# A change to a kernel

A Trainium2 kernel in Tile for eight cores. Each change is traced through the code before it is run; then its result is given, and at the end why.

## The inputs

From the reference program:

~~~python
D_MODEL = 2048
BATCH = 1
SEQ = 256
DEPTH = 2
CHUNK = 64
D_MIX = D_MODEL
SSD_HEAD_DIM = 64
SSD_INNER = D_MIX // 2
SSD_HEADS = SSD_INNER // SSD_HEAD_DIM
SSD_GROUPS = 2
SSD_STATE = 128
SSD_CONV = 4
ATT_HEAD_DIM = 64
ATT_HEADS = (D_MIX // 4) // ATT_HEAD_DIM
ATT_KV_HEADS = 2
WINDOW = 128
WIN_CHUNKS = WINDOW // CHUNK
POOL_DIM = D_MIX // 4
POOL_WINDOWS = (2, 4, 8, 16)
POOL_GROUPS = len(POOL_WINDOWS)
POOL_GROUP_DIM = POOL_DIM // POOL_GROUPS
D_FF = 5632
FFN_CONV = 3
EPS = 1e-6
Z_COLS = SSD_INNER
XBC_COLS = SSD_INNER + 2 * SSD_GROUPS * SSD_STATE
DT_COLS = SSD_HEADS
Q_COLS = ATT_HEADS * ATT_HEAD_DIM
KV_COLS = ATT_KV_HEADS * ATT_HEAD_DIM
IN_COLS = Z_COLS + XBC_COLS + DT_COLS + Q_COLS + 2 * KV_COLS + POOL_DIM
MIX_OUT = SSD_INNER + Q_COLS + POOL_DIM
kernel_name = "hybrid_ssd_swa_pool_sandwich"
_drawn_inputs = setup_float32
def setup_float32(seed: int = 0) -> dict:
    key = jax.random.key(0)
    ks = jax.random.split(key, 24)
    f32 = jnp.float32
    nrm = lambda k, shape, sc: jax.random.normal(k, shape, f32) * sc
    dt0 = jnp.exp(jax.random.uniform(ks[5], (DEPTH, SSD_HEADS), f32, np.log(1e-3), np.log(1e-1)))
    return {
        "x": jax.random.normal(ks[0], (BATCH, SEQ, D_MODEL), f32),
        "norm_mix_pre": 1.0 + nrm(ks[1], (DEPTH, D_MODEL), 0.05),
        "w_in": nrm(ks[2], (DEPTH, D_MODEL, IN_COLS), D_MODEL ** -0.5),
        "conv_w": nrm(ks[3], (DEPTH, SSD_CONV, XBC_COLS), SSD_CONV ** -0.5),
        "conv_b": nrm(ks[4], (DEPTH, XBC_COLS), 0.01),
        "dt_bias": dt0 + jnp.log(-jnp.expm1(-dt0)),
        "a_log": jnp.log(jax.random.uniform(ks[6], (DEPTH, SSD_HEADS), f32, 1.0, 16.0)),
        "d_skip": 1.0 + nrm(ks[7], (DEPTH, SSD_HEADS), 0.1),
        "ssd_norm": 1.0 + nrm(ks[8], (DEPTH, SSD_INNER), 0.05),
        "attn_sinks": nrm(ks[9], (DEPTH, ATT_HEADS), 1.0),
        "pool_w": nrm(ks[10], (DEPTH, POOL_GROUPS, POOL_GROUP_DIM, POOL_GROUP_DIM), POOL_GROUP_DIM ** -0.5),
        "pool_scale": 1.0 + nrm(ks[11], (DEPTH, POOL_DIM), 0.1),
        "w_out": nrm(ks[12], (DEPTH, MIX_OUT, D_MODEL), MIX_OUT ** -0.5),
        "norm_mix_post": 1.0 + nrm(ks[13], (DEPTH, D_MODEL), 0.05),
        "norm_ffn_pre": 1.0 + nrm(ks[14], (DEPTH, D_MODEL), 0.05),
        "ffn_up": nrm(ks[15], (DEPTH, D_MODEL, 2 * D_FF), D_MODEL ** -0.5),
        "ffn_conv_w": nrm(ks[16], (DEPTH, FFN_CONV, 2 * D_FF), FFN_CONV ** -0.5),
        "ffn_conv_b": nrm(ks[17], (DEPTH, 2 * D_FF), 0.01),
        "ffn_down": nrm(ks[18], (DEPTH, D_FF, D_MODEL), D_FF ** -0.5),
        "norm_ffn_post": 1.0 + nrm(ks[19], (DEPTH, D_MODEL), 0.05),
    }
def setup_float32(seed=0):
    import zlib
    import numpy as np
    out = dict(_drawn_inputs(seed))
    spreads = {}
    factors = {'conv_b': 4.257, 'attn_sinks': 4.812, 'ffn_conv_b': 4.865}
    for name, (base, spread) in spreads.items():
        noise = np.random.default_rng([zlib.crc32(name.encode()), seed]).standard_normal(out[name].shape)
        drawn = base * np.exp(spread * noise) if base else spread * noise
        out[name] = __import__('jax').numpy.asarray(drawn.astype(out[name].dtype))
    for name, factor in factors.items():
        out[name] = (out[name] * factor).astype(out[name].dtype)
    return out
def setup_inputs():
    return {k: jnp.asarray(v).astype(jnp.bfloat16) for k, v in setup_float32(0).items()}
~~~

## The kernel

This version passes the check below. Parts that the changes do not touch are left out, as marked.

~~~python
import numpy as np
import ml_dtypes
import concourse.bass as bass
from concourse import mybir
BF = mybir.dt.bfloat16
F32 = mybir.dt.float32
I32 = mybir.dt.int32
ALU = mybir.AluOpType
ACTF = mybir.ActivationFunctionType
AX = mybir.AxisListType
NC8 = 8
KT = 16
HT = 128
OT = 16
NEG = -1.0e30
EPS = 1e-6
ALL8 = ("core_a", "core_b", "hbm")
def input_shard_spec():
    return {
        "ffn_down": (None, ALL8, None),
# ... lines 21 to 28 left out
def _tables():
# ... lines 30 to 32 left out
    negm = np.where(p[:, None] <= p[None, :], 0.0, NEG).astype(np.float32)
    cf = np.concatenate([ident, tri, np.ones((128, 128), np.float32), negm], axis=1)
    cb = np.concatenate([ident, np.ones((128, 128), np.float32)], axis=1).astype(ml_dtypes.bfloat16)
    pf = np.zeros((8, 128, 384 + 128), np.float32)
    pb = np.zeros((8, 128, 384), np.float32)
    for c in range(8):
        slope = 2.0 ** (-8.0 * (c + 1) / 8.0)
        for T in range(2):
# ... lines 41 to 46 left out
            if T == 0:
                pf[c, :, 0:128] = b
            else:
                pf[c, :, 128:384] = b
        r = np.arange(8)
        pf[c, 0:8, 384:512] = (r // 4 == c // 4)[:, None].astype(np.float32)
# ... lines 53 to 56 left out
        P = np.where((s <= t) & (s > t - win), 1.0 / cnt, 0.0) - (s == t)
        pb[c, :, 0:128] = P[0:128, 0:128]
        pb[c, :, 128:256] = P[0:128, 128:256]
        pb[c, :, 256:384] = P[128:256, 128:256]
    return cf, cb, pf, pb.astype(ml_dtypes.bfloat16)
def kernel(tc, ins, outs):
# ... lines 63 to 71 left out
    ga = nc.s_assert_within(pida >> 2, 0, 1, skip_runtime_bounds_check_because="partition_id is below 8")
    gg = nc.s_assert_within(pidg >> 2, 0, 1, skip_runtime_bounds_check_because="partition_id is below 8")
    gs = nc.s_assert_within(pid >> 2, 0, 1, skip_runtime_bounds_check_because="partition_id is below 8")
    gh = nc.s_assert_within(pid >> 1, 0, 3, skip_runtime_bounds_check_because="partition_id is below 8")
    V, S, T_, G = nc.vector, nc.scalar, nc.tensor, nc.gpsimd
    from contextlib import ExitStack
    es = ExitStack()
    with es:
        cpool = es.enter_context(tc.sbuf_pool(name="const", bufs=1))
        wpool = es.enter_context(tc.sbuf_pool(name="wts", bufs=1))
        xp = es.enter_context(tc.sbuf_pool(name="xchg", bufs=1))
        sp = es.enter_context(tc.sbuf_pool(name="work", bufs=2))
        st = es.enter_context(tc.sbuf_pool(name="stat", bufs=2))
        pmm = es.enter_context(tc.psum_pool(name="pmm", bufs=4))
        psm = es.enter_context(tc.psum_pool(name="psm", bufs=4))
        def mm_tile(dt=F32, shape=(128, 512)):
# ... lines 88 to 93 stand in the diff
        cf = cpool.tile([128, 512], F32, name="cf")
        pf = cpool.tile([128, 512], F32, name="pf")
        pb = cpool.tile([128, 384], BF, name="pb")
        rN = cpool.tile([128, 128], BF, name="rN")
        r2 = cpool.tile([64, 128], BF, name="r2")
        rF = sp.tile([8, 1408], BF, name="rF", tag="so")
        srow = cpool.tile([1, 16], BF, name="srow")
# ... lines 101 to 108 stand in the diff
        norms = ("norm_mix_pre", "norm_mix_post", "norm_ffn_pre", "norm_ffn_post")
        cw = ins["conv_w"].rearrange("l t c -> (l t) c")
        offs_a = (pida * 128, ga * 128 + 1024, ga * 128 + 1280)
        offs_g = (pidg * 128, gg * 128 + 1024, gg * 128 + 1280)
        def nrow(D, i):
            D(rN[32 * i:32 * i + 32, :], ins[norms[i]].rearrange("l (k p) -> (l k) p", p=128))
        nrow(DA, 0)
        for j in range(3):
            DA(r2[8 * j:8 * j + 8, :], cw[:, bass.ds(offs_a[j], 128)])
        DA(cf[:], cf_d[:])
        for j in range(3):
            DG(r2[24 + 2 * j:26 + 2 * j, :], ins["conv_b"][:, bass.ds(offs_g[j], 128)])
        for i in range(1, 4):
            nrow(DG, i)
        DG(r2[30:32, :], ins["ssd_norm"][:, :])
        DG(r2[32:34, 64:128], ins["pool_scale"][:, :])
        for i, (nm, n) in enumerate((("dt_bias", 4), ("a_log", 4), ("d_skip", 4), ("attn_sinks", 2))):
            DG(srow[0:1, 4 * i:4 * i + n], ins[nm].rearrange("l h -> (l h)").unsqueeze(0))
        DG(pf[:], pf_d[bass.ds(pidg, 1), :, :].rearrange("o p f -> (o p) f"))
        DG(pb[:], pb_d[bass.ds(pidg, 1), :, :].rearrange("o p f -> (o p) f"))
        for h in range(2):
            DG(xo[OT * h:OT * h + OT, :], ins["x"][0, bass.ds(pidg * OT + h * HT, OT), :])
        FFC = ((0, 0, 704), (704, 5632 + 640, 64), (768, 5632, 640))
        fw = ins["ffn_conv_w"].rearrange("l t c -> (l t) c")
        for d0, s0, n in FFC:
            DG(rF[0:6, d0:d0 + n], fw[:, bass.ds(pidg * 704 + s0, n)])
            DG(rF[6:8, d0:d0 + n], ins["ffn_conv_b"][:, bass.ds(pidg * 704 + s0, n)])
        Wl = []
        bulk = []
        def wdma(dst, src, depth):
            i = nc.sync.dma_start(dst, src)
            if depth and len(bulk) >= depth:
# ... lines 141 to 148 stand in the diff
                t = dst if dst is not None else wpool.tile([128, KT, n], BF, name=f"w_{name}", tag=f"w_{name}")
                st_ = KT // parts
                for i in range(parts):
                    wdma(t[:, i * st_:(i + 1) * st_, c0:c0 + n], win[:, i * st_:(i + 1) * st_, bass.ds(off, n)], dep)
                return t
            g = gs
            W["x"] = col("x", pid * 128 + 1024, 128)
            if l == 0:
                nc.sync.dma_start(xt[1][:], ins["x"][0, HT:2 * HT, :])
            vud = wpool.tile([128, KT, 194], BF, name="w_vud", tag="w_vud")
            W["B"] = col("B", g * 128 + 2048, 128)
            col("dt", pid * 2 + 2560, 2, dst=vud, c0=192, parts=1)
            W["C"] = col("C", g * 128 + 2304, 128)
            col("v", g * 64 + 3216, 64, dst=vud, c0=0, parts=2)
            col("u", gh * 128 + 3344, 128, dst=vud, c0=64)
            W["vud"] = vud
            qk = wpool.tile([128, KT, 128], BF, name="w_qk", tag="w_qk")
            col("q", pid * 64 + 2576, 64, dst=qk, c0=0, parts=2)
            col("k", g * 64 + 3088, 64, dst=qk, c0=64, parts=2)
            W["qk"] = qk
            W["z"] = col("z", pid * 128, 128)
# ... lines 170 to 177 stand in the diff
                wdma(wo[1][64:128, c], ins["w_out"][l, bass.ds(pid * 64 + 1536, 64), c], dep)
            for i in range(2):
# ... lines 180 to 185 stand in the diff
                t = wpool.tile([128, 2, 1408], BF, name=f"w_up{k}", tag=f"w_up{k}")
                for d0, s0, n in FFC:
# ... lines 188 to 193 stand in the diff
                t = wpool.tile([128, 2048], BF, name=f"w_dn{k}", tag=f"w_dn{k}")
                for i in range(2):
                    c = slice(1024 * i, 1024 * i + 1024)
# ... lines 197 to 205 stand in the diff
        scf = cpool.tile([128, 16], F32, name="scf")
        nega = cpool.tile([128, 4], F32, name="nega")
        dg = [cpool.tile([128, 12, 128], BF, name=f"diag{l}") for l in range(2)]
        def gcol(nm, l):
            return pcN[:, nm * 32 + l * 16:nm * 32 + l * 16 + 16]
        def make_diag(l):
            for j in range(3):
                for t in range(4):
                    c = 8 * j + 4 * l + t
                    V.tensor_scalar(dg[l][:, 4 * j + t, :], identb, pc2[:, c:c + 1], None, op0=ALU.mult)
        ps = sm_tile(BF, (128, 32))
        T_.transpose(ps[:], rN[0:32, :], identb[0:32, 0:32])
        V.tensor_copy(pcN[:, 0:32], ps[:])
        def params_mix():
            ps = sm_tile(BF, (128, 34))
            T_.transpose(ps[:], r2[0:34, :], identb[0:34, 0:34])
            V.tensor_copy(pc2[:], ps[:])
            make_diag(0)
            ps = sm_tile(F32, (128, 16))
            T_.matmul(ps[:, 0:14], onesb[0:1, :], srow[0:1, 0:14], start=True, stop=True)
            for hd in range(2):
                T_.matmul(ps[64 * hd:64 * hd + 64, 14:16], onesb[0:1, 0:64],
                          srow[0:1, 8 + hd:12:2], start=True, stop=True)
            V.tensor_copy(scf[:], ps[:])
            S.activation(nega[:], scf[:, 4:8], ACTF.Exp)
        def params_rest():
            ps = sm_tile(BF, (128, 128))
            T_.transpose(ps[:], rN[:], identb)
            V.tensor_copy(pcN[:, 32:128], ps[:, 32:128])
            ps = sm_tile(BF, (128, 11, 8))
            for j in range(11):
                T_.transpose(ps[:, j, :], rF[:, 128 * j:128 * j + 128], identb[0:8, 0:8])
            V.tensor_copy(pcF[:], ps[:])
            make_diag(1)
            ps = sm_tile(BF, (128, KT, 2 * OT))
            for k in range(KT):
# ... lines 242 to 250 stand in the diff
            V.memset(raw[j][:, 0:3], 0.0)
        xbc = [cpool.tile([128, 3, HT], BF, name=f"xbc{h}") for h in range(2)]
        kT = cpool.tile([64, 256], BF, name="kT")
        vu = [cpool.tile([128, 192], BF, name=f"vu{h}") for h in range(2)]
        xdt = [cpool.tile([128, 2, 64], BF, name=f"xdt{h}") for h in range(2)]
        la = [cpool.tile([128, 2], F32, name=f"la{h}") for h in range(2)]
# ... lines 257 to 292 stand in the diff
                for i in range(4):
                    k = 4 * k4 + i
                    T_.transpose(ps[:, i * 128:(i + 1) * 128], xt[h][:, k * 128:(k + 1) * 128], identb)
                for i in range(4):
                    k = 4 * k4 + i
                    o = hC[h][:, k, :]
                    i_ = ps[:, i * 128:(i + 1) * 128]
                    if i % 2:
                        V.tensor_scalar(o, i_, pcN[:, k:k + 1], None, op0=ALU.mult)
# ... lines 302 to 310 stand in the diff
            nsem[0] += 1
            return s
        def a2a(h, src):
            s = next_sem()
            inc = cc.remote_dma_broadcast_einops(rA[h][:], src[:], remote_sem=s, rearrange="R p S f -> S p R f")
            cc.wait_inc(s, inc, acquire=[rA[h][:]])
        def ag(h, src):
            s = next_sem()
            inc = cc.remote_dma_broadcast_einops(rG[h][:], src[:], remote_sem=s, repeat="R p k t -> S p R k t")
            cc.wait_inc(s, inc, acquire=[rG[h][:]])
        def sigmoid(x, shape):
            sg = sp.tile(list(shape), F32, name="sg", tag=f"sg{shape[1]}")
            x_ = x if len(x.shape) == 3 else x.unsqueeze(1)
            S.activation(sg[:], x_, ACTF.Exp, scale=-1.0)
# ... lines 325 to 335 stand in the diff
                    if l:
                        T_.matmul(ps[:].rearrange("p (r t) -> p r t", r=8), w[:, k, :], rG[h][:, :, k, :],
                                  start=(k == 0), stop=(k == KT - 1))
# ... lines 339 to 352 stand in the diff
            V.scalar_tensor_tensor(ab[:], xb[:], -1.0, xb[:], op0=ALU.mult, op1=ALU.min)
            e = st.tile([128, 2], F32, name="e", tag="e")
            S.activation(e[:], ab[:], ACTF.Exp)
            S.activation(e[:], e[:], ACTF.Ln, bias=1.0)
            dtv = st.tile([128, 2], F32, name="dtv", tag="dtv")
# ... lines 358 to 363 stand in the diff
            T_.matmul(pcum[:], trif, la[h][:], start=(h == 0), stop=True)
            V.tensor_scalar(ncum[h][:], pcum[:], -1.0, None, op0=ALU.mult)
            prow = sm_tile(F32, (128, 2, 128))
            for hd in range(2):
# ... lines 368 to 382 stand in the diff
                            dtv[:].unsqueeze(2).to_broadcast([128, 2, 64]), op=ALU.mult)
            M = []
# ... lines 385 to 402 stand in the diff
                    T_.matmul(py[64 * hd:64 * hd + 64, :], xdt[sblk][:, hd, :], M[sblk][:, hd, :],
# ... lines 404 to 486 stand in the diff
                for i in range(4):
                    k = 4 * k4 + i
                    T_.matmul(ps[:, i * 128:(i + 1) * 128], W["o"][1][:, k * 128:(k + 1) * 128], cat[:], start=True, stop=False)
# ... lines 490 to 495 stand in the diff
            if k4 % 2:
                V.tensor_copy(o, i_)
            else:
                S.activation(o, i_, ACTF.Copy)
        def norm_step(l, h, which, last=False):
            gpost = gcol(1 if which == 0 else 3, l)
# ... lines 502 to 526 stand in the diff
                w0 = pcF[:, :, 3 * l]
                w1 = pcF[:, :, 3 * l + 1]
                V.tensor_tensor(corr[:, :, 0], halo[:, :, 1], w1, op=ALU.mult)
                V.tensor_tensor(ctmp[:], halo[:, :, 0], w0, op=ALU.mult)
# ... lines 531 to 616 stand in the diff
~~~

## The check

Each version is built for the chip and then run in the instruction-level simulator with its race detector on. The run must end, and the outputs must be finite and agree with the reference within bounds. A version can fail by a data race, a semaphore race, a deadlock, NaN or inf, wrong values, a read of memory that it has not written, or a refusal by the build. The simulator fills memory that was never written with NaN and refuses most reads of bytes that still belong to an earlier tile. Tile gives a tile its slot at its first write; tiles of one tag take their slots in the order in which the code first writes them, while other ready work may be reordered; a deadlock over slots is found when the kernel is built. The race detector takes semaphore waits and drains, with what follows from them, as order. Queue order serves between TensorE's matmuls and transposes, except in the row-tile case below; on another engine it does not order a compute instruction's write after an earlier compute instruction's read, whatever the distance. It also counts as data races, when nothing orders them, two engines on one PSUM bank and 32-partition quadrant, reads included; two matmuls from different row tiles of one tiling mode into one bank and quadrant; and two Pool instructions in which different Q7 cores both read or both write the same 16 partitions, the cores being counted from each operand's start partition. A wait on an engine's compute instruction covers its earlier compute instructions. Most reads of SBUF or PSUM bytes last written under another tensor's name are refused, padding included.

## Change 1, to the kernel above

~~~diff
--- before.py
+++ after.py
@@ -88,6 +88,14 @@
             return pmm.tile(list(shape), dt, name="mm", tag="mm")
         def sm_tile(dt=F32, shape=(128, 512)):
             return psm.tile(list(shape), dt, name="sm", tag="sm")
+        rA = [xp.tile([128, 8, KT * OT], BF, name=f"rA{h}") for h in range(2)]
+        rG = [xp.tile([128, 8, KT, OT], BF, name=f"rG{h}") for h in range(2)]
+        rS = [xp.tile([8, HT], F32, name=f"rS{h}") for h in range(2)]
+        hC = [xp.tile([128, KT, HT], BF, name=f"hC{h}") for h in range(2)]
+        cc = es.enter_context(tc.collective(
+            replica_groups=[list(range(8))],
+            shared_outs=[t[:] for t in rA + rG + rS + hC], sems=20))
+        S.preload_act_table_set("natural_log_exp_and_others")
         xt = [sp.tile([128, 2048], BF, name=f"xt{h}", tag="send") for h in range(2)]
         xo = sp.tile([2 * OT, 2048], BF, name="xo", tag="so")
         cb = cpool.tile([128, 256], BF, name="cb")
@@ -101,8 +109,8 @@
         identb, onesb = cb[:, 0:128], cb[:, 128:256]
         identf, trif, onesf, negm = (cf[:, i * 128:(i + 1) * 128] for i in range(4))
         V.memset(r2[32:34, :], 0.0)
-        magic = cpool.tile([128, 16], I32, name="magic")
-        V.memset(magic[:], 0x5F3759E0)
+        epst = cpool.tile([128, 1], F32, name="epst")
+        V.memset(epst[:], EPS)
         nc.sync.dma_start(xt[0][:], ins["x"][0, 0:HT, :])
         DA, DG = nc.scalar.dma_start, G.dma_start
         DA(cb[:], cb_d[:])
@@ -141,8 +149,9 @@
                 tc.add_manual_dep(i.ins, bulk[-depth], mybir.DependencyInfo(
                     mybir.DependencyClass.Sync, mybir.DependencyReason.DATA), reason="bulk load depth")
             bulk.append(i.ins.name)
-        def load_weights(l):
+        def load_in(l):
             W = {}
+            Wl.append(W)
             win = ins["w_in"][l, :, :].rearrange("(k p) c -> p k c", p=128)
             dep = 3 if l else 0
             def col(name, off, n, dst=None, c0=0, parts=4):
@@ -170,8 +179,9 @@
             pw = wpool.tile([128, 64], BF, name="w_pw", tag="w_pw")
             wdma(pw[:], ins["pool_w"][l, 0, :, :], dep)
             W["pw"] = pw
+        def load_o(l):
+            W, dep = Wl[l], 3
             wo = [wpool.tile([128, 2048], BF, name=f"w_o{i}", tag=f"w_o{i}") for i in range(2)]
-            dep = 3
             for i in range(2):
                 c = slice(1024 * i, 1024 * i + 1024)
                 wdma(wo[1][0:64, c], ins["w_out"][l, bass.ds(pid * 64 + 1024, 64), c], dep)
@@ -180,6 +190,8 @@
                 c = slice(1024 * i, 1024 * i + 1024)
                 wdma(wo[0][:, c], ins["w_out"][l, bass.ds(pid * 128, 128), c], dep)
             W["o"] = wo
+        def load_up(l):
+            W, dep = Wl[l], 3
             up = ins["ffn_up"][l, :, :].rearrange("(k p) c -> p k c", p=128)
             ups = []
             for k in range(0, KT, 2):
@@ -188,6 +200,8 @@
                     wdma(t[:, :, d0:d0 + n], up[:, k:k + 2, bass.ds(pid * 704 + s0, n)], dep)
                 ups.append(t)
             W["up"] = ups
+        def load_dn(l):
+            W, dep = Wl[l], 3
             dns = []
             for k in range(6):
                 n = 128 if k < 5 else 64
@@ -197,9 +211,10 @@
                     wdma(t[0:n, c], ins["ffn_down"][l, 128 * k:128 * k + n, c], dep)
                 dns.append(t)
             W["dn"] = dns
-            Wl.append(W)
-        load_weights(0)
-        S.preload_act_table_set("natural_log_exp_and_others")
+        load_in(0)
+        load_o(0)
+        load_up(0)
+        load_dn(0)
         pcN = cpool.tile([128, 128], F32, name="pcN")
         pc2 = cpool.tile([128, 34], F32, name="pc2")
         pcF = cpool.tile([128, 11, 8], F32, name="pcF")
@@ -242,9 +257,6 @@
                 T_.transpose(ps[:, k, :], xo[:, k * 128:(k + 1) * 128], identb[0:2 * OT, 0:2 * OT])
             for h in range(2):
                 V.tensor_copy(xres[h][:], ps[:, :, OT * h:OT * h + OT])
-        rA = [xp.tile([128, 8, KT * OT], BF, name=f"rA{h}") for h in range(2)]
-        rG = [xp.tile([128, 8, KT, OT], BF, name=f"rG{h}") for h in range(2)]
-        rS = [xp.tile([8, HT], F32, name=f"rS{h}") for h in range(2)]
         xres = [cpool.tile([128, KT, OT], F32, name=f"xres{h}") for h in range(2)]
         raw = [cpool.tile([128, 3 + 256], BF, name=f"raw{j}") for j in range(3)]
         for j in range(3):
@@ -257,36 +269,25 @@
         laB = [cpool.tile([128, 2, 128], F32, name=f"laB{h}") for h in range(2)]
         ncum = [cpool.tile([128, 2], F32, name=f"ncum{h}") for h in range(2)]
         halo = cpool.tile([128, 11, 2], F32, name="halo")
-        def newton_rsqrt(ss, n, shape, scale, name):
-            P, F = shape
-            v = st.tile([P, F], F32, name=f"v_{name}", tag=f"v_{name}")
-            V.tensor_scalar(v[:], ss, scale, EPS, op0=ALU.mult, op1=ALU.add)
-            y = st.tile([P, F], F32, name=f"y_{name}", tag=f"y_{name}")
-            t = st.tile([P, F], F32, name=f"t_{name}", tag=f"t_{name}")
-            V.tensor_scalar(t[:].bitcast(I32), v[:].bitcast(I32), 1, -1, op0=ALU.arith_shift_right, op1=ALU.bitwise_xor)
-            V.tensor_tensor(y[:].bitcast(I32), t[:].bitcast(I32), magic[0:P, 0:F], op=ALU.add)
-            for _ in range(2):
-                V.tensor_tensor(t[:], y[:], y[:], op=ALU.mult)
-                V.scalar_tensor_tensor(t[:], t[:], -0.5, v[:], op0=ALU.mult, op1=ALU.mult)
-                V.scalar_tensor_tensor(y[:], t[:], 1.5, y[:], op0=ALU.add, op1=ALU.mult)
+        def rsqrt(ss, shape, scale, name):
+            y = st.tile(list(shape), F32, name=f"y_{name}", tag=f"y_{name}")
+            S.activation(y[:], ss, ACTF.Ln, scale=scale, bias=epst[0:shape[0], :])
+            S.activation(y[:], y[:], ACTF.Exp, scale=-0.5)
             return y
         def bk(ap):
             return ap.unsqueeze(2).to_broadcast([128, KT, OT])
         def bt(ap):
             return ap.unsqueeze(1).to_broadcast([128, KT, OT])
-        def col_stats(src, name):
-            sq = st.tile([128, KT, OT], BF, name=f"sq_{name}", tag="sq")
-            S.activation(sq[:], src, ACTF.Square)
+        def col_sum(sq):
             ps = sm_tile(F32, (128, OT))
             for k in range(KT):
                 T_.matmul(ps[:], onesb, sq[:, k, :], start=(k == 0), stop=(k == KT - 1))
-            return newton_rsqrt(ps[:], OT, (128, OT), 1.0 / 2048, "c")
-        hC = [xp.tile([128, KT, HT], BF, name=f"hC{h}") for h in range(2)]
+            return ps
         for h in range(2):
             junk = hC[h][:].rearrange("p k t -> p (k t)")
             ssx = st.tile([128, 1], F32, name="ssx", tag="ssx")
             S.activation(junk, xt[h][:], ACTF.Square, accum_out=ssx[:])
-            r = newton_rsqrt(ssx[:], 1, (128, 1), 1.0 / 2048, "x")
+            r = rsqrt(ssx[:], (128, 1), 1.0 / 2048, "x")
             V.tensor_scalar(xt[h][:], xt[h][:], r[:], None, op0=ALU.mult)
             for k4 in range(4):
                 ps = sm_tile(BF, (128, 512))
@@ -302,9 +303,6 @@
                     else:
                         S.activation(o, i_, ACTF.Copy, scale=pcN[:, k:k + 1])
         params_mix()
-        cc = es.enter_context(tc.collective(
-            replica_groups=[list(range(8))],
-            shared_outs=[t[:] for t in rA + rG + rS + hC], sems=20))
         nsem = [0]
         def next_sem():
             s = cc.sems[nsem[0]]
@@ -325,11 +323,11 @@
             S.activation(sg[:], sg[:], ACTF.Ln, bias=1.0)
             S.activation(sg[:], sg[:], ACTF.Exp, scale=-1.0)
             return sg
-        def mixer_in(l, h):
+        def mixer(l, h):
             W = Wl[l]
             c0, c1 = HT * h, HT * (h + 1)
-            if l:
-                V.tensor_copy(hC[h][:].rearrange("p k (r t) -> p k r t", r=8), rG[h][:].rearrange("p r k t -> p k r t"))
+            nk = HT * (h + 1)
+            sink = scf[:, 12 + l:13 + l]
             def proj(w):
                 ps = mm_tile(F32, (128, HT))
                 for k in range(KT):
@@ -339,14 +337,17 @@
                     else:
                         T_.matmul(ps[:], w[:, k, :], hC[h][:, k, :], start=(k == 0), stop=(k == KT - 1))
                 return ps
-            conv = []
             for j, nm in enumerate(("x", "B", "C")):
                 ps = proj(W[nm])
-                V.tensor_copy(raw[j][:, 3 + c0:3 + c1], ps[:])
+                if l and j == 0:
+                    for i in range(2):
+                        V.tensor_copy(hC[h][:, 8 * i:8 * i + 8, :].rearrange("p k (r t) -> p k r t", r=8),
+                                      rG[h][:, :, 8 * i:8 * i + 8, :].rearrange("p r k t -> p k r t"))
+                S.activation(raw[j][:, 3 + c0:3 + c1], ps[:], ACTF.Copy)
+                yield 1.05, 0.0, True
             psv = mm_tile(F32, (128, 194))
             for k in range(KT):
                 T_.matmul(psv[:], hC[h][:, k, :], W["vud"][:, k, :], start=(k == 0), stop=(k == KT - 1))
-            V.tensor_copy(vu[h][:], psv[:, 0:192])
             xb = st.tile([128, 2], F32, name="xb", tag="xb")
             V.tensor_tensor(xb[:], psv[:, 192:194], scf[:, 2 * l:2 * l + 2], op=ALU.add)
             ab = st.tile([128, 2], F32, name="ab", tag="ab")
@@ -358,6 +359,25 @@
             V.scalar_tensor_tensor(dtv[:], xb[:], 0.0, e[:], op0=ALU.max, op1=ALU.add)
             V.scalar_tensor_tensor(la[h][:], dtv[:], -1.0, nega[:, 2 * l:2 * l + 2], op0=ALU.mult, op1=ALU.mult)
             V.tensor_copy(laB[h][:], la[h][:].unsqueeze(2).to_broadcast([128, 2, 128]))
+            S.activation(vu[h][:], psv[:, 0:192], ACTF.Copy)
+            yield 1.6, 0.0, False
+            xb3 = sp.tile([128, 3, HT], F32, name="xb3", tag="xb3")
+            for j in range(3):
+                ps = sm_tile(F32, (128, HT))
+                for t in range(4):
+                    T_.matmul(ps[:], dg[l][:, 4 * j + t, :], raw[j][:, c0 + t:c0 + t + HT], start=(t == 0), stop=(t == 3))
+                V.tensor_scalar(xb3[:, j, :], ps[:], pc2[:, 24 + 2 * j + l:25 + 2 * j + l], -40.0, op0=ALU.add, op1=ALU.max)
+            sg = sigmoid(xb3[:], (128, 3, HT))
+            V.tensor_tensor(xbc[h][:], xb3[:], sg[:], op=ALU.mult)
+            xsT, Ct = xbc[h][:, 0, :], xbc[h][:, 2, :]
+            yield 0.8, 0.0, True
+            pqk = proj(W["qk"])
+            qT = sp.tile([64, HT], BF, name="qT", tag="qT")
+            V.tensor_copy(qT[:], pqk[0:64, :])
+            S.activation(kT[:, c0:c1], pqk[64:128, :], ACTF.Copy)
+            yield 1.05, 0.0, False
+            while h and ("ssd", l) not in done:
+                yield 0.0, 0.3, False
             pcum = sm_tile(F32, (128, 2))
             if h:
                 T_.matmul(pcum[:], onesf, la[0][:], start=True, stop=False)
@@ -368,15 +388,34 @@
                 if h:
                     T_.matmul(prow[:, hd, :], laB[0][:, hd, :], onesf, start=True, stop=False)
                 T_.matmul(prow[:, hd, :], laB[h][:, hd, :], trif, start=(h == 0), stop=True)
-            xb3 = sp.tile([128, 3, HT], F32, name="xb3", tag="xb3")
-            for j in range(3):
-                ps = sm_tile(F32, (128, HT))
-                for t in range(4):
-                    T_.matmul(ps[:], dg[l][:, 4 * j + t, :], raw[j][:, c0 + t:c0 + t + HT], start=(t == 0), stop=(t == 3))
-                V.tensor_scalar(xb3[:, j, :], ps[:], pc2[:, 24 + 2 * j + l:25 + 2 * j + l], -40.0, op0=ALU.add, op1=ALU.max)
-            sg = sigmoid(xb3[:], (128, 3, HT))
-            V.tensor_tensor(xbc[h][:], xb3[:], sg[:], op=ALU.mult)
-            xsT, Ct = xbc[h][:, 0, :], xbc[h][:, 2, :]
+            arg = sp.tile([128, 2, HT], F32, name="arg", tag="arg")
+            V.tensor_tensor(arg[:], prow[:], negm.unsqueeze(1).to_broadcast([128, 2, 128]), op=ALU.add)
+            decs = []
+            for sblk in range(h + 1):
+                dec = sp.tile([128, 2, HT], F32, name="dec", tag=f"dec{sblk}")
+                src = arg if sblk == h else prow
+                for hd in range(2):
+                    S.activation(dec[:, hd, :], src[:, hd, :], ACTF.Exp, bias=ncum[sblk][:, hd:hd + 1])
+                decs.append(dec)
+            cat = sp.tile([128, HT], BF, name="cat", tag="cat")
+            pS = sm_tile(F32, (128, 256))
+            T_.matmul(pS[:, 0:nk], qT[:], kT[:, 0:nk], start=True, stop=True)
+            s = sp.tile([128, 256], F32, name="s", tag="s")
+            bias = pf[:, 0:128] if h == 0 else pf[:, 128:384]
+            V.scalar_tensor_tensor(s[:, 0:nk], pS[:, 0:nk], 0.125, bias, op0=ALU.mult, op1=ALU.add)
+            yield 1.2, 0.0, True
+            pz = proj(W["z"])
+            if l == 0 and h == 1:
+                load_in(1)
+            nm = st.tile([128, 1], F32, name="nm", tag="nm")
+            V.tensor_reduce(nm[:], s[:, 0:nk], axis=AX.X, op=ALU.max)
+            V.tensor_scalar(nm[:], nm[:], sink, -1.0, op0=ALU.max, op1=ALU.mult)
+            den = st.tile([128, 1], F32, name="den", tag="den")
+            p = s
+            S.activation(p[:, 0:nk], s[:, 0:nk], ACTF.Exp, bias=nm[:], accum_out=den[:])
+            es_ = st.tile([128, 1], F32, name="es", tag="es")
+            S.activation(es_[:], sink, ACTF.Exp, bias=nm[:])
+            yield 1.05, 0.4, False
             px = sm_tile(BF, (128, 128))
             T_.transpose(px[:], xsT, identb)
             V.tensor_tensor(xdt[h][:], px[:].rearrange("p (h c) -> p h c", h=2),
@@ -385,18 +424,23 @@
             for sblk in range(h + 1):
                 pcb = sm_tile(F32, (128, HT))
                 T_.matmul(pcb[:], xbc[sblk][:, 1, :], Ct, start=True, stop=True)
-                dec = sp.tile([128, 2, HT], F32, name="dec", tag="dec")
-                if sblk == h:
-                    arg = sp.tile([128, 2, HT], F32, name="arg", tag="arg")
-                    V.tensor_tensor(arg[:], prow[:], negm.unsqueeze(1).to_broadcast([128, 2, 128]), op=ALU.add)
-                    src = arg
-                else:
-                    src = prow
-                for hd in range(2):
-                    S.activation(dec[:, hd, :], src[:, hd, :], ACTF.Exp, bias=ncum[sblk][:, hd:hd + 1])
                 m = sp.tile([128, 2, HT], BF, name=f"M{sblk}", tag=f"M{sblk}")
-                V.tensor_tensor(m[:], dec[:], pcb[:].unsqueeze(1).to_broadcast([128, 2, HT]), op=ALU.mult)
+                V.tensor_tensor(m[:], decs[sblk][:], pcb[:].unsqueeze(1).to_broadcast([128, 2, HT]), op=ALU.mult)
                 M.append(m)
+            zc = sp.tile([128, HT], F32, name="zc", tag="zc")
+            V.tensor_scalar(zc[:], pz[:], -40.0, None, op0=ALU.max)
+            sg = sigmoid(zc[:], (128, 1, HT))
+            pp = sm_tile(F32, (128, HT))
+            if h:
+                T_.matmul(pp[:], vu[0][:, 64:192], pb[:, 128:256], start=True, stop=False)
+                T_.matmul(pp[:], vu[1][:, 64:192], pb[:, 256:384], start=False, stop=True)
+            else:
+                T_.matmul(pp[:], vu[0][:, 64:192], pb[:, 0:128], start=True, stop=True)
+            ppb = sp.tile([128, HT], BF, name="ppb", tag="ppb")
+            S.activation(ppb[:], pp[:], ACTF.Copy)
+            if not h:
+                done.add(("ssd", l))
+            yield 0.4, 0.4, False
             py = sm_tile(F32, (128, HT))
             for hd in range(2):
                 for sblk in range(h + 1):
@@ -404,83 +448,50 @@
                               start=(sblk == 0), stop=(sblk == h))
             yv = sp.tile([128, HT], F32, name="yv", tag="yv")
             V.scalar_tensor_tensor(yv[:], xsT, scf[:, 14 + l:15 + l], py[:], op0=ALU.mult, op1=ALU.add)
-            pz = proj(W["z"])
-            zc = sp.tile([128, HT], F32, name="zc", tag="zc")
-            V.tensor_scalar(zc[:], pz[:], -40.0, None, op0=ALU.max)
-            sg = sigmoid(zc[:], (128, 1, HT))
             sz = sp.tile([128, HT], F32, name="sz", tag="sz")
             V.tensor_tensor(sz[:], zc[:], sg[:, 0, :], op=ALU.mult)
             yg = sp.tile([128, HT], F32, name="yg", tag="yg")
             V.tensor_tensor(yg[:], sz[:], yv[:], op=ALU.mult)
             sq = sp.tile([128, HT], BF, name="sqy", tag="sqy")
             S.activation(sq[:], yg[:], ACTF.Square)
+            yield 0.3, 0.6, False
             pss = sm_tile(F32, (1, HT))
             T_.matmul(pss[:], onesb[:, 0:1], sq[:], start=True, stop=True)
             ssr = sp.tile([1, HT], F32, name="ssr", tag="ssr")
             V.tensor_copy(ssr[:], pss[:])
-            s = next_sem()
-            inc = cc.remote_dma_broadcast_einops(rS[h][:], ssr[:], remote_sem=s, repeat="R p f -> S (R p) f")
-            cc.wait_inc(s, inc, acquire=[rS[h][:]])
-            pqk = proj(W["qk"])
-            qT = sp.tile([64, HT], BF, name="qT", tag="qT")
-            V.tensor_copy(qT[:], pqk[0:64, :])
-            V.tensor_copy(kT[:, c0:c1], pqk[64:128, :])
-            return dict(yg=yg, qT=qT)
-        def mixer_out(l, h, d):
-            W = Wl[l]
-            sink = scf[:, 12 + l:13 + l]
-            c0, c1 = HT * h, HT * (h + 1)
-            nk = HT * (h + 1)
-            cat = sp.tile([128, HT], BF, name="cat", tag="cat")
-            pS = sm_tile(F32, (128, 256))
-            T_.matmul(pS[:, 0:nk], d["qT"][:], kT[:, 0:nk], start=True, stop=True)
-            s = sp.tile([128, 256], F32, name="s", tag="s")
-            bias = pf[:, 0:128] if h == 0 else pf[:, 128:384]
-            V.scalar_tensor_tensor(s[:, 0:nk], pS[:, 0:nk], 0.125, bias, op0=ALU.mult, op1=ALU.add)
-            nm = st.tile([128, 1], F32, name="nm", tag="nm")
-            V.tensor_reduce(nm[:], s[:, 0:nk], axis=AX.X, op=ALU.max)
-            V.tensor_scalar(nm[:], nm[:], sink, -1.0, op0=ALU.max, op1=ALU.mult)
-            den = st.tile([128, 1], F32, name="den", tag="den")
-            p = sp.tile([128, 256], F32, name="p", tag="p")
-            S.activation(p[:, 0:nk], s[:, 0:nk], ACTF.Exp, bias=nm[:], accum_out=den[:])
-            es_ = st.tile([128, 1], F32, name="es", tag="es")
-            S.activation(es_[:], sink, ACTF.Exp, bias=nm[:])
+            sem = next_sem()
+            inc = cc.remote_dma_broadcast_einops(rS[h][:], ssr[:], remote_sem=sem, repeat="R p f -> S (R p) f")
+            cc.wait_inc(sem, inc, acquire=[rS[h][:]])
+            pm = sm_tile(F32, (128, HT))
+            T_.matmul(pm[64:128, :], W["pw"][:], ppb[:], start=True, stop=True)
+            V.tensor_scalar(cat[64:128, :], pm[64:128, :], pc2[64:128, 32 + l:33 + l], None, op0=ALU.mult)
             V.tensor_tensor(den[:], den[:], es_[:], op=ALU.add)
             V.reciprocal(den[:], den[:])
             pbf = sp.tile([128, 256], BF, name="pbf", tag="pbf")
             V.tensor_scalar(pbf[:, 0:nk], p[:, 0:nk], den[:], None, op0=ALU.mult)
-            po = sm_tile(F32, (64, HT))
+            yield 0.2, 0.4, False
             ppt = sm_tile(BF, (128, 2, HT))
             for b in range(h + 1):
                 T_.transpose(ppt[:, b, :], pbf[:, 128 * b:128 * b + 128], identb)
             pT = sp.tile([128, 2, HT], BF, name="pT", tag="pT")
             V.tensor_copy(pT[:, 0:h + 1, :], ppt[:, 0:h + 1, :])
+            yield 0.2, 0.4, False
+            po = sm_tile(F32, (64, HT))
             for b in range(h + 1):
                 T_.matmul(po[:], vu[b][:, 0:64], pT[:, b, :], start=(b == 0), stop=(b == h))
             V.tensor_copy(cat[0:64, :], po[:])
-            pp = sm_tile(F32, (128, HT))
-            if h:
-                T_.matmul(pp[:], vu[0][:, 64:192], pb[:, 128:256], start=True, stop=False)
-                T_.matmul(pp[:], vu[1][:, 64:192], pb[:, 256:384], start=False, stop=True)
-            else:
-                T_.matmul(pp[:], vu[0][:, 64:192], pb[:, 0:128], start=True, stop=True)
-            ppb = sp.tile([128, HT], BF, name="ppb", tag="ppb")
-            V.tensor_copy(ppb[:], pp[:])
-            pm = sm_tile(F32, (128, HT))
-            T_.matmul(pm[64:128, :], W["pw"][:], ppb[:], start=True, stop=True)
-            V.tensor_scalar(cat[64:128, :], pm[64:128, :], pc2[64:128, 32 + l:33 + l], None, op0=ALU.mult)
-            return cat, None
-        def mixer_fin(l, h, d, cat, gm):
-            W = Wl[l]
+            yield 0.2, 2.5, False
             pt = sm_tile(F32, (128, 1))
             T_.matmul(pt[:], rS[h][:], pf[0:8, 384:385], start=True, stop=True)
-            r = newton_rsqrt(pt[:], 1, (128, 1), 1.0 / 512, "s")
+            r = rsqrt(pt[:], (128, 1), 1.0 / 512, "s")
             rB = sp.tile([128, 128], F32, name="rB", tag="rB")
             V.tensor_copy(rB[:], r[:].to_broadcast([128, 128]))
+            yield 0.1, 0.8, False
             pr_ = sm_tile(F32, (128, HT))
             T_.matmul(pr_[:], rB[:], identf, start=True, stop=True)
             yn = sp.tile([128, HT], BF, name="yn", tag="yn")
-            V.scalar_tensor_tensor(yn[:], d["yg"][:], pc2[:, 30 + l:31 + l], pr_[:], op0=ALU.mult, op1=ALU.mult)
+            V.scalar_tensor_tensor(yn[:], yg[:], pc2[:, 30 + l:31 + l], pr_[:], op0=ALU.mult, op1=ALU.mult)
+            yield 0.3, 0.4, False
             send = sp.tile([128, 8, KT, OT], BF, name="send", tag="send")
             for k4 in range(4):
                 ps = mm_tile(F32, (128, 512))
@@ -490,6 +501,9 @@
                     T_.matmul(ps[:, i * 128:(i + 1) * 128], W["o"][0][:, k * 128:(k + 1) * 128], yn[:], start=False, stop=True)
                 evac(send, k4, ps)
             a2a(h, send[:].rearrange("p s k t -> p s (k t)"))
+            if l == 0 and h == 1:
+                load_o(1)
+            yield 2.1, 4.0, False
         def evac(send, k4, ps):
             o = send[:, :, 4 * k4:4 * k4 + 4, :].rearrange("p s k t -> p k s t")
             i_ = ps[:].rearrange("p (k s t) -> p k s t", k=4, s=8)
@@ -502,25 +516,37 @@
             pm = sm_tile(F32, (128, KT, OT))
             for r in range(8):
                 T_.matmul(pm[:].rearrange("p k t -> p (k t)"), identb, rA[h][:, r, :], start=(r == 0), stop=(r == 7))
-            r1 = col_stats(pm[:], "a")
+            sq = st.tile([128, KT, OT], BF, name="sq", tag="sq")
+            S.activation(sq[:], pm[:], ACTF.Square)
             mg = sp.tile([128, KT, OT], F32, name="mg", tag="mg")
             V.tensor_tensor(mg[:], pm[:], bk(gpost), op=ALU.mult)
+            yield 1.1, 0.4, False
+            ps = col_sum(sq)
+            r1 = rsqrt(ps[:], (128, OT), 1.0 / 2048, "c")
             V.tensor_tensor(mg[:], mg[:], bt(r1[:]), op=ALU.mult)
             V.tensor_tensor(xres[h][:], xres[h][:], mg[:], op=ALU.add)
             if last:
+                yield 0.5, 1.6, False
                 return
             gpre = gcol(2, l) if which == 0 else gcol(0, l + 1)
-            r2 = col_stats(xres[h][:], "b")
+            sq = st.tile([128, KT, OT], BF, name="sq", tag="sq")
+            S.activation(sq[:], xres[h][:], ACTF.Square)
             xg = sp.tile([128, KT, OT], F32, name="mg", tag="mg")
             V.tensor_tensor(xg[:], xres[h][:], bk(gpre), op=ALU.mult)
+            yield 0.5, 2.2, False
+            ps = col_sum(sq)
+            r2 = rsqrt(ps[:], (128, OT), 1.0 / 2048, "c")
             hs = sp.tile([128, KT, OT], BF, name="hs", tag="hs")
             V.tensor_tensor(hs[:], xg[:], bt(r2[:]), op=ALU.mult)
             ag(h, hs)
-        def ffn_up(l, h):
+            yield 0.5, 4.0, True
+        def ffn(l, h):
             W = Wl[l]
             hT = rG[h]
             def w(t, j):
                 return pcF[:, j, 3 * l + t:3 * l + t + 1]
+            while h and ("up", l) not in done:
+                yield 0.0, 0.3, True
             if h:
                 corr = st.tile([128, 11, 2], F32, name="corr", tag="corr")
                 ctmp = st.tile([128, 11], F32, name="ctmp", tag="ctmp")
@@ -531,86 +557,108 @@
                 V.tensor_tensor(corr[:, :, 0], corr[:, :, 0], ctmp[:], op=ALU.add)
                 V.tensor_tensor(corr[:, :, 1], halo[:, :, 1], w0, op=ALU.mult)
             act = [sp.tile([128, HT], BF, name=f"act{i}", tag=f"act{i}") for i in range(6)]
-            def tile_conv(j):
+            def tile_conv(j, c):
                 ps = mm_tile(F32, (128, HT))
                 for k in range(KT):
                     T_.matmul(ps[:].rearrange("p (r t) -> p r t", r=8), W["up"][k // 2][:, k % 2, 128 * j:128 * j + 128],
                               hT[:, :, k, :], start=(k == 0), stop=(k == KT - 1))
-                c = sp.tile([128, HT], F32, name="c", tag="cv", bufs=4)
-                S.activation(c[:], ps[:], ACTF.Identity, scale=w(2, j), bias=pcF[:, j, 6 + l:7 + l])
+                S.activation(c, ps[:], ACTF.Identity, scale=w(2, j), bias=pcF[:, j, 6 + l:7 + l])
                 V.scalar_tensor_tensor(c[:, 1:HT], ps[:, 0:HT - 1], w(1, j), c[:, 1:HT], op0=ALU.mult, op1=ALU.add)
                 V.scalar_tensor_tensor(c[:, 2:HT], ps[:, 0:HT - 2], w(0, j), c[:, 2:HT], op0=ALU.mult, op1=ALU.add)
                 if h:
                     V.tensor_tensor(c[:, 0:2], c[:, 0:2], corr[:, j, :], op=ALU.add)
                 else:
                     V.tensor_copy(halo[:, j, :], ps[:, HT - 2:HT])
-                return c
-            for i in range(5):
-                cg = tile_conv(i)
-                cv = tile_conv(6 + i)
-                gl = sp.tile([128, HT], F32, name="gl", tag="gl")
-                S.activation(gl[:], cg[:], ACTF.Gelu_apprx_tanh)
-                V.tensor_tensor(act[i][:], gl[:], cv[:], op=ALU.mult)
-            c = tile_conv(5)
-            gl = sp.tile([128, HT], F32, name="gl", tag="gl")
-            S.activation(gl[0:64, :], c[0:64, :], ACTF.Gelu_apprx_tanh)
-            cv = sp.tile([64, HT], F32, name="cv5", tag="cv5")
-            V.tensor_copy(cv[:], c[64:128, :])
-            V.tensor_tensor(act[5][0:64, :], gl[0:64, :], cv[:], op=ALU.mult)
-            return act
-        def ffn_down(l, h, act):
-            W = Wl[l]
+            for b in range(3):
+                cg = sp.tile([128, 2, HT], F32, name="cg", tag="cg")
+                cv = sp.tile([128, 2, HT], F32, name="cv", tag="cv")
+                for i in range(2):
+                    tile_conv(2 * b + i, cg[:, i, :])
+                    yield 1.05, 0.0, True
+                V.tensor_scalar(cg[:], cg[:], -7.0, None, op0=ALU.max) if b < 2 else [
+                    V.tensor_scalar(cg[:, 0, :], cg[:, 0, :], -7.0, None, op0=ALU.max),
+                    V.tensor_copy(cv[0:64, 1, :], cg[64:128, 1, :]),
+                    V.tensor_scalar(cg[0:64, 1, :], cg[0:64, 1, :], -7.0, None, op0=ALU.max)]
+                u = sp.tile([128, 2, HT], F32, name="u", tag="u")
+                if b < 2:
+                    views = [(cg[:], u[:])]
+                else:
+                    views = [(cg[:, 0, :], u[:, 0, :]), (cg[0:64, 1, :], u[0:64, 1, :])]
+                for x_, u_ in views:
+                    S.activation(u_, x_, ACTF.Square)
+                    V.tensor_scalar(u_, u_, 0.0713548162726, 1.59576912161, op0=ALU.mult, op1=ALU.add)
+                    V.tensor_tensor(u_, u_, x_, op=ALU.mult)
+                    S.activation(u_, u_, ACTF.Exp, scale=-1.0)
+                    S.activation(u_, u_, ACTF.Ln, bias=1.0)
+                    S.activation(u_, u_, ACTF.Exp, scale=-1.0)
+                for i in range(2):
+                    j = 2 * b + i
+                    n = 128
+                    if j < 5:
+                        tile_conv(6 + j, cv[:, i, :])
+                        yield 1.05, 0.0, True
+                    else:
+                        n = 64
+                    V.tensor_tensor(cv[0:n, i, :], cv[0:n, i, :], cg[0:n, i, :], op=ALU.mult)
+                    V.tensor_tensor(act[j][0:n, :], cv[0:n, i, :], u[0:n, i, :], op=ALU.mult)
+            if l == 0 and h == 1:
+                load_up(1)
+            if not h:
+                done.add(("up", l))
             send = sp.tile([128, 8, KT, OT], BF, name="send", tag="send")
-            for k4 in range(4):
-                ps = mm_tile(F32, (128, 512))
-                for i in range(4):
-                    k = 4 * k4 + i
-                    for f in range(6):
-                        n = 128 if f < 5 else 64
-                        T_.matmul(ps[:, i * 128:(i + 1) * 128], W["dn"][f][0:n, k * 128:(k + 1) * 128], act[f][0:n, :],
-                                  start=(f == 0), stop=(f == 5))
-                evac(send, k4, ps)
+            pss = [mm_tile(F32, (128, 512)) for _ in range(4)]
+            for fs in ((0, 1, 2, 3), (4, 5)):
+                for k4 in range(4):
+                    for i in range(4):
+                        k = 4 * k4 + i
+                        for f in fs:
+                            n = 128 if f < 5 else 64
+                            T_.matmul(pss[k4][:, i * 128:(i + 1) * 128], W["dn"][f][0:n, k * 128:(k + 1) * 128], act[f][0:n, :],
+                                      start=(f == 0 and i == 0), stop=(f == 5 and i == 3))
+                    if fs[0] == 4:
+                        evac(send, k4, pss[k4])
+                if fs[0] == 0:
+                    yield 4.2, 0.0, False
             a2a(h, send[:].rearrange("p s k t -> p s (k t)"))
+            if l == 0 and h == 1:
+                load_dn(1)
+            yield 2.1, 4.0, False
         def final(h):
             so = sp.tile([OT, 2048], BF, name="so", tag="so")
             for q in range(4):
                 ps = sm_tile(F32, (OT, 512))
                 for i in range(4):
                     T_.transpose(ps[:, i * 128:(i + 1) * 128], xres[h][:, 4 * q + i, :], identf)
-                V.tensor_copy(so[:, 512 * q:512 * q + 512], ps[:])
+                if q % 2:
+                    V.tensor_copy(so[:, 512 * q:512 * q + 512], ps[:])
+                else:
+                    S.activation(so[:, 512 * q:512 * q + 512], ps[:], ACTF.Copy)
             rO = hC[h][:].rearrange("p k t -> p (k t)")
-            s = next_sem()
-            inc = cc.remote_dma_broadcast_einops(rO, so[:], remote_sem=s, repeat="R p f -> S (R p) f")
-            cc.wait_inc(s, inc, acquire=[rO])
+            sem = next_sem()
+            inc = cc.remote_dma_broadcast_einops(rO, so[:], remote_sem=sem, repeat="R p f -> S (R p) f")
+            cc.wait_inc(sem, inc, acquire=[rO])
             nc.sync.dma_start(outs[0][0, HT * h:HT * (h + 1), :], rO)
-        def mixer_rest(l, h, d):
-            cat, _ = mixer_out(l, h, d)
-            mixer_fin(l, h, d, cat, None)
-        dA = mixer_in(0, 0)
-        dB = mixer_in(0, 1)
-        mixer_rest(0, 0, dA)
-        params_rest()
-        mixer_rest(0, 1, dB)
-        load_weights(1)
-        norm_step(0, 0, 0)
-        norm_step(0, 1, 0)
-        a = ffn_up(0, 0)
-        ffn_down(0, 0, a)
-        norm_step(0, 0, 1)
-        b = ffn_up(0, 1)
-        ffn_down(0, 1, b)
-        dA = mixer_in(1, 0)
-        norm_step(0, 1, 1)
-        mixer_rest(1, 0, dA)
-        dB = mixer_in(1, 1)
-        norm_step(1, 0, 0)
-        mixer_rest(1, 1, dB)
-        norm_step(1, 1, 0)
-        a = ffn_up(1, 0)
-        ffn_down(1, 0, a)
-        norm_step(1, 0, 1, last=True)
-        final(0)
-        b = ffn_up(1, 1)
-        ffn_down(1, 1, b)
-        norm_step(1, 1, 1, last=True)
-        final(1)
+        done = set()
+        def half(h):
+            for l in range(2):
+                yield from mixer(l, h)
+                if l == 0 and h == 0:
+                    params_rest()
+                yield from norm_step(l, h, 0)
+                yield from ffn(l, h)
+                yield from norm_step(l, h, 1, last=(l == 1))
+            final(h)
+        gens = [half(0), half(1)]
+        ready, bulky, pe = [0.0, 0.0], [True, True], 0.0
+        while any(g is not None for g in gens):
+            live = [i for i in range(2) if gens[i] is not None]
+            i = min(live, key=lambda i: (max(ready[i], pe), bulky[i], i if bulky[i] else 0, ready[i]))
+            t0 = max(ready[i], pe)
+            try:
+                cost, lat, nb = next(gens[i])
+            except StopIteration:
+                gens[i] = None
+                continue
+            pe = t0 + cost
+            ready[i] = pe + lat
+            bulky[i] = nb
~~~

### Trace

1. The diff, hunk by hunk.
- `rA`, `rG`, `rS`, `hC`, `cc` and the table preload move to the top. `cc` is now entered before the first local write of `hC`.
- `magic` becomes `epst` [128,1] F32, memset to EPS.
- `load_weights` splits into `load_in`, `load_o`, `load_up`, `load_dn`. `Wl.append(W)` moves into `load_in`.
- `newton_rsqrt` becomes `rsqrt` (Ln, Exp). `col_stats` becomes `col_sum`.
- `mixer_in`, `mixer_out` and `mixer_fin` become one generator `mixer`, with `dec0`/`dec1` tags, `p = s`, and several evacuations moved to ScalarE.
- `norm_step` and `ffn` become generators. Gelu becomes Square/Exp/Ln/Exp arithmetic in tags `cg`, `cv`, `u`.
- The down projection holds four `mm` banks over a yield, with `start=(f == 0 and i == 0)`.
- `final` alternates engines. A Python scheduler interleaves `half(0)` and `half(1)`.

2. Collective entry. Can an early `cc` leave a buffer unwritten or raced? `rA`, `rG` and `rS` were already unwritten at entry; only `hC` changes. Locally it is written by `junk`, then by the transposes' evacuation, before projections read it. Peers write `hC` only in `final`, whose `so` needs the last FFN exchange from every core, and that send follows this core's `psv` reads of `hC`. Sems: a2a 8, ag 6, rS 4, final 2, total 20, equal to `sems=20`.

3. Remote reuse. Layer 1 reads `rG[h]` in `proj` and in the copy to `hC`; could a peer's next `ag` land early? That `ag` follows `norm_step`, which needs this core's `a2a`, sent after `yn` and `cat`, hence after `proj` of x, B, C, qk, z and after `psv`. `rS[h]` of layer 1 is sent after a peer has this core's layer 0 `ag`, which follows the `pt` matmul's read. `rA[h]` is rewritten only after this core's `ag`, later than the `pm` reads. Each half has its own buffers, so these chains do not mix.

4. `rsqrt`. `S.activation(y[:], ss, ACTF.Ln, scale=scale, bias=epst[0:shape[0], :])` takes a [P,1] bias, and `ss` is SBUF or PSUM; ScalarE may read both. Widths 1 and 16 match `y`. `exp(-0.5*ln(v))` is the intended value, well within bf16 needs. `epst` is memset first.

5. Gelu. u = x(1.5958 + 0.07135x²), then exp(-ln(1+exp(-u))) is the sigmoid, and x times it is tanh-gelu. With x clamped at -7, u is about -35.6 and exp gives about 3e15, finite. Large positive x gives exp 0, ln 0, result 1. For b=2, `cg[:, 1, :]` is tile 5: gate in lanes 0:64, value in 64:128. The copy to `cv[0:64, 1, :]` precedes the clamp, and the clamp touches only 0:64. `tile_conv(10)` fills `cv[:, 0, :]`. Lanes 64:128 of `u[:, 1]` and `cv[:, 1]` in that block are never read, since `n = 64`. Unwritten bytes stay unread.

6. Down projection flags. For bank k4 the first matmul (i=0, f=0) has start and clears the bits of the bank in all four quadrants, as the Trainium skill's PSUM page states. Then f=1..3 add into columns 0:128. For i=1, f=0, start is false: columns 128:256 have clear bits, so the product overwrites; f=1..3 add. The pass (4, 5) has no start and adds everywhere. The page names this idiom for groups on disjoint columns. The stop flag has no observable effect on hardware by the same page. Values are right.

7. The four banks over the yield. `mm` has bufs=4, so `pss` takes all of them. If the other half wrote its mixer `send` in that gap, its `mm` tile would wait for `pss`, `pss` for evacuation into this half's `send`, and that `send` for its turn after the other's first write: a cycle. Can the Python scheduler produce it? The yield is `4.2, 0.0, False`. At equal time a bulky other half loses; a non-bulky one with an earlier `ready` wins. The schedule must be run.

8. Run by hand. Half 0 does x,B,C,v,conv,qk,scores,z to pe=8.85, ready 9.25. Half 1 starts at 8.85 and the two interleave. Half 0 sets `("ssd", 0)` at 10.3, and half 1 reaches its scores step at 16.75, with no spin. Half 0's mixer send is traced ending 22.7, half 1's ending 30.8. Half 0's `ag` ends 31.4, ready 35.4; half 1's `ag` ends 41.1, ready 45.1 and bulky. Half 0's eleven convs end at 48.45 and pass one at 52.65: half 1 is bulky, so half 0 takes pass two at once, to 54.75.

9. Middle and last trips. Half 1's convs run 54.75 to 68.4; half 0's `ag` ends 65.25, leaving it bulky with ready 69.25. Half 1's first pass ends 72.6 and its second follows, to 74.7. In layer 1, half 0's convs end 124.55, while half 1's `ag` ended 121.4, ready 125.4, bulky. First pass 128.75, second next. Half 1's last down projection comes later; half 0 holds only the short `last` norm and `final`, neither of which uses `mm` or tag `send`. The cycle of step 7 never forms.

10. Weight loads. `load_in(1)` is traced in half 1's z step (about 18), `load_o(1)` near 30.8, `load_up(1)` near 68.4, `load_dn(1)` near 74.7. Half 0 begins `mixer(1, 0)` at 74.7, so every dictionary key exists. `load_in(1)` also rewrites tag `w_pw` (one slot) before half 1's `pm` matmul reads the layer 0 `pw`. The release waits for that matmul, which needs `ppb` and the old `pw`, neither of which comes from the queued loads. The new load waits without a cycle.

11. Other tags held over yields. `cat`, `s`, `den`, `es`, `dec0`, `zc`, `yg`, `ppb`, `cg`, `cv`, `u`: one live tile per half against bufs=2. `sq` and `mg` are replaced within a step after their last reader. `sm` tiles are all evacuated within their step; `pz` is the only other `mm` tile held over a yield, and `zc` frees it independently.

12. State shared between halves. Half 1 reads `la[0]`, `ncum[0]`, `xbc[0]`, `vu[0]`, `kT` after `("ssd", l)`; half 0 rewrites them for layer 1 only from 74.7 on, after half 1's layer 0 mixer at 30.8. `halo` is read after `("up", l)`. `params_rest` is traced with half 0's first norm step, at 26.7, before any use of `pcN[:, 32:]`, `pcF`, `xres` or `dg[1]`.

13. Space: weights total 104640 bytes per partition and exchange 25600. The work pools grow by about 2 KiB net, and the total of about 206.7 KiB is just below 208 KiB.

14. Weighing. The riskiest access is the pair of down passes holding all `mm` banks; it is closed by `yield 0.5, 4.0, True` leaving the other half bulky in the first three cases, and by the other half having only its last norm and `final` left in the fourth. The written bits and the remote reuse also close. The forecast is a pass, the remaining doubt lying in the build's slot order over so much interleaving.

Verdict before the run: it passes the check (chance of passing: 77 in 100).

### Result

The version passed the check.

## Why change 1 passed

A near version read memory that it had not written, or went out of bounds:

~~~text
concourse.bass_interp.WorkerFailure: Worker process crashed during simulation: 1 (exit code 1), 2 (exit code 1), 3 (exit code 1), 4 (exit code 1), 5 (exit code 1), 6 (exit code 1), 7 (exit code 1), 8 (exit code 1)
Worker 1 raised RuntimeError: Attempt to read data for sbuf tensor halo_301 (id: 74) accessed memory that's partially uninitialized
(The other workers' errors are in this exception's `raised`, and on stderr.)
~~~

From that version to this one:

~~~diff
--- before.py
+++ after.py
@@ -377,4 +377,6 @@
             S.activation(kT[:, c0:c1], pqk[64:128, :], ACTF.Copy)
             yield 1.05, 0.0, False
+            while h and ("ssd", l) not in done:
+                yield 0.0, 0.3, False
             pcum = sm_tile(F32, (128, 2))
             if h:
@@ -437,4 +439,6 @@
             ppb = sp.tile([128, HT], BF, name="ppb", tag="ppb")
             S.activation(ppb[:], pp[:], ACTF.Copy)
+            if not h:
+                done.add(("ssd", l))
             yield 0.4, 0.4, False
             py = sm_tile(F32, (128, HT))
@@ -542,4 +546,6 @@
             def w(t, j):
                 return pcF[:, j, 3 * l + t:3 * l + t + 1]
+            while h and ("up", l) not in done:
+                yield 0.0, 0.3, True
             if h:
                 corr = st.tile([128, 11, 2], F32, name="corr", tag="corr")
@@ -598,4 +604,6 @@
             if l == 0 and h == 1:
                 load_up(1)
+            if not h:
+                done.add(("up", l))
             send = sp.tile([128, 8, KT, OT], BF, name="send", tag="send")
             pss = [mm_tile(F32, (128, 512)) for _ in range(4)]
@@ -607,5 +615,5 @@
                             n = 128 if f < 5 else 64
                             T_.matmul(pss[k4][:, i * 128:(i + 1) * 128], W["dn"][f][0:n, k * 128:(k + 1) * 128], act[f][0:n, :],
-                                      start=(f == 0), stop=(f == 5))
+                                      start=(f == 0 and i == 0), stop=(f == 5 and i == 3))
                     if fs[0] == 4:
                         evac(send, k4, pss[k4])
@@ -631,4 +639,5 @@
             cc.wait_inc(sem, inc, acquire=[rO])
             nc.sync.dma_start(outs[0][0, HT * h:HT * (h + 1), :], rO)
+        done = set()
         def half(h):
             for l in range(2):
@@ -644,5 +653,5 @@
         while any(g is not None for g in gens):
             live = [i for i in range(2) if gens[i] is not None]
-            i = min(live, key=lambda i: (max(ready[i], pe), bulky[i], ready[i], i))
+            i = min(live, key=lambda i: (max(ready[i], pe), bulky[i], i if bulky[i] else 0, ready[i]))
             t0 = max(ready[i], pe)
             try:
~~~

The place most exposed is `halo`. Half 0 writes it in `V.tensor_copy(halo[:, j, :], ps[:, HT - 2:HT])`; half 1 reads it at the head of `ffn` through `halo[:, :, 1]` and `halo[:, :, 0]`. A Python scheduler fixes the order in which these lines are traced, so a read traced before its write has no producer to wait for.

The passing version keeps the order with `while h and ("up", l) not in done:`. Half 0 adds that key only after its conv loop, when the `halo` columns of all eleven tiles are written. The selection key also puts half 0 first between bulky steps that tie on start time.

The near version has neither the gate nor that key; its bulky ties went by `ready[i]`. Its message names `halo_301` as partially uninitialized, which fits half 1 reading `halo` after half 0 had written only some tiles. The `halo` gate and the key both bear on this; which one alone would suffice was not run.

The near version also had `start=(f == 0)` in a bank whose four column groups now stay open over two passes. By the PSUM page, each later start clears the bank's written bits, so pass two would overwrite the sums of groups 0 to 2. The run stopped at `halo` and does not show this. `start=(f == 0 and i == 0)` prevents it.

On a chip. No chip run of this version is shown, and a pass in the simulator leaves that open.

The trace in hindsight. The forecast was right. Step 12 carries the closing line for `halo`, "read after `("up", l)`"; step 6 closes the accumulation flags by the written-bits rule. Step 14 ranked the held `mm` banks as riskiest, while the near version's message points to `halo`.

Step 11 is right that `pz` is the only other `mm` tile held over a yield: `psv` and the other `proj` results are `mm` tiles too, but they are evacuated before their yields.

Step 10 rests on the builder's slot release, and the clock figures of steps 8 and 9 on hand sums; the pass settles that the build found no slot cycle.

To carry over. When straight-line code is split into interleaved generators that share a buffer, check that the reader is traced after the last write that it needs, by a gate or by the order of the schedule; when one PSUM bank holds several column groups open across passes on the same quadrants, check that no matmul after the first one there starts.
